# A change to a kernel

A Trainium2 kernel in Tile. Each change is traced through the code before it is run; then its result is given, and at the end why.

## The reference

~~~python
import jax
import jax.numpy as jnp
from jax import lax
import numpy as np
D_MODEL = 1024
BATCH = 1
SEQ = 256
DEPTH = 1
D_MIX = D_MODEL
D_POOL = D_MIX // 2
D_ATTN = D_MIX - D_POOL
POOL_WINDOWS = (2, 4, 8, 16)
N_POOL_GROUPS = len(POOL_WINDOWS)
POOL_GROUP_DIM = D_POOL // N_POOL_GROUPS
HEAD_DIM = 64
N_HEADS = D_ATTN // HEAD_DIM
DILATION_PAIRS = ((128, 1), (512, 4), (2048, 16))
Q_BLOCK = 128
D_PROJ_IN = D_POOL + 3 * D_ATTN
D_FF = 2816
N_MOD = 9
EPS = 1e-6
kernel_name = "hybrid_pool_dilated_attn_macaron_block"
def rmsnorm(x, g):
    xf = x.astype(jnp.float32)
    y = xf * lax.rsqrt(jnp.mean(xf * xf, axis=-1, keepdims=True) + EPS)
    return (y * g.astype(jnp.float32)).astype(x.dtype)
def modulate(n, shift, scale):
    return n * (1 + scale) + shift
def swiglu(n, w_gate, w_up, w_down):
    return (jax.nn.silu(n @ w_gate) * (n @ w_up)) @ w_down
def alibi_slopes(n_heads):
    return jnp.exp2(-8.0 * jnp.arange(1, n_heads + 1, dtype=jnp.float32) / n_heads)
def multiscale_pool(u, w_pool, pool_scale):
    B, S, C = u.shape
    uf = u.astype(jnp.float32)
    cs0 = jnp.pad(jnp.cumsum(uf, axis=1), ((0, 0), (1, 0), (0, 0)))
    t = jnp.arange(S)
    groups = []
    for g, w in enumerate(POOL_WINDOWS):
        sl = slice(g * POOL_GROUP_DIM, (g + 1) * POOL_GROUP_DIM)
        csg = cs0[..., sl]
        lower = jnp.pad(csg[:, :S + 1 - w], ((0, 0), (w - 1, 0), (0, 0)))
        count = jnp.minimum(t + 1, w).astype(jnp.float32)[None, :, None]
        mean = (csg[:, 1:] - lower) / count
        groups.append(mean - uf[..., sl])
    pooled = jnp.stack(groups, axis=2)
    y = jnp.einsum('bsgc,gcd->bsgd', pooled, w_pool.astype(jnp.float32)).reshape(B, S, C)
    return (y * pool_scale.astype(jnp.float32)).astype(u.dtype)
def dilated_attention(q, k, v):
    B, S, H, Dh = q.shape
    n_blk = S // Q_BLOCK
    slopes = alibi_slopes(H)
    scale = Dh ** -0.5
    def block(i):
        t0 = i * Q_BLOCK
        t = t0 + jnp.arange(Q_BLOCK)
        qb = lax.dynamic_slice_in_dim(q, t0, Q_BLOCK, axis=1).astype(jnp.float32) * scale
        mxs, dens, nums = [], [], []
        for window, dil in DILATION_PAIRS:
            dist = dil * jnp.arange(window // dil + 1)
            idx = t[:, None] - dist[None, :]
            valid = idx >= 0
            idx = jnp.maximum(idx, 0)
            kg = jnp.take(k, idx, axis=1).astype(jnp.float32)
            vg = jnp.take(v, idx, axis=1).astype(jnp.float32)
            s = jnp.einsum('bqhd,bqjhd->bqhj', qb, kg)
            s = s - slopes[:, None] * dist.astype(jnp.float32)[None, :]
            s = jnp.where(valid[None, :, None, :], s, -jnp.inf)
            mx = jnp.max(s, axis=-1)
            p = jnp.exp(s - mx[..., None])
            dens.append(jnp.sum(p, axis=-1))
            nums.append(jnp.einsum('bqhj,bqjhd->bqhd', p, vg))
            mxs.append(mx)
        m_all = jnp.stack(mxs)
        w_r = jnp.exp(m_all - jnp.max(m_all, axis=0))
        num = sum(w_r[r][..., None] * nums[r] for r in range(len(DILATION_PAIRS)))
        den = sum(w_r[r] * dens[r] for r in range(len(DILATION_PAIRS)))
        return (num / den[..., None]).astype(q.dtype)
    out = lax.map(block, jnp.arange(n_blk))
    return jnp.moveaxis(out, 0, 1).reshape(B, S, H, Dh)
def hybrid_mixer(n, w_in, w_pool, pool_scale, w_out):
    B, S, _ = n.shape
    z = n @ w_in
    u, q, k, v = jnp.split(z, [D_POOL, D_POOL + D_ATTN, D_POOL + 2 * D_ATTN], axis=-1)
    y_pool = multiscale_pool(u, w_pool, pool_scale)
    hs = (B, S, N_HEADS, HEAD_DIM)
    y_attn = dilated_attention(q.reshape(hs), k.reshape(hs), v.reshape(hs)).reshape(B, S, D_ATTN)
    return jnp.concatenate([y_pool, y_attn], axis=-1) @ w_out
def setup_inputs(seed: int = 0) -> dict:
    key = jax.random.key(seed)
    ks = jax.random.split(key, 20)
    f32 = jnp.float32
    L, D = DEPTH, D_MODEL
    def nrm(k, shape, fan_in, mult=1.0):
        return jax.random.normal(k, shape, f32) * (mult * fan_in ** -0.5)
    def gain(k, shape):
        return 1.0 + 0.05 * jax.random.normal(k, shape, f32)
    return {
        "x": jax.random.normal(ks[0], (BATCH, SEQ, D), f32),
        "c": jax.random.normal(ks[1], (BATCH, D), f32),
        "w_ada": nrm(ks[2], (L, D, N_MOD * D), D, 0.5),
        "b_ada": 0.02 * jax.random.normal(ks[3], (L, N_MOD * D), f32),
        "g_ffn1": gain(ks[4], (L, D)),
        "w1_gate": nrm(ks[5], (L, D, D_FF), D),
        "w1_up": nrm(ks[6], (L, D, D_FF), D),
        "w1_down": nrm(ks[7], (L, D_FF, D), D_FF),
        "g_mix": gain(ks[8], (L, D)),
        "w_in": nrm(ks[9], (L, D, D_PROJ_IN), D),
        "w_pool": nrm(ks[10], (L, N_POOL_GROUPS, POOL_GROUP_DIM, POOL_GROUP_DIM), POOL_GROUP_DIM),
        "pool_scale": gain(ks[11], (L, D_POOL)),
        "w_out": nrm(ks[12], (L, D_MIX, D), D_MIX),
        "g_ffn2": gain(ks[13], (L, D)),
        "w2_gate": nrm(ks[14], (L, D, D_FF), D),
        "w2_up": nrm(ks[15], (L, D, D_FF), D),
        "w2_down": nrm(ks[16], (L, D_FF, D), D_FF),
        "g_final": gain(ks[17], (D,)),
    }
def reference(x, c, w_ada, b_ada, g_ffn1, w1_gate, w1_up, w1_down, g_mix, w_in, w_pool,
              pool_scale, w_out, g_ffn2, w2_gate, w2_up, w2_down, g_final):
    h = x
    for l in range(DEPTH):
        mod = (jax.nn.silu(c) @ w_ada[l] + b_ada[l])[:, None, :]
        sh1, sc1, gt1, sh2, sc2, gt2, sh3, sc3, gt3 = jnp.split(mod, N_MOD, axis=-1)
        n = modulate(rmsnorm(h, g_ffn1[l]), sh1, sc1)
        h = h + 0.5 * gt1 * swiglu(n, w1_gate[l], w1_up[l], w1_down[l])
        n = modulate(rmsnorm(h, g_mix[l]), sh2, sc2)
        h = h + gt2 * hybrid_mixer(n, w_in[l], w_pool[l], pool_scale[l], w_out[l])
        n = modulate(rmsnorm(h, g_ffn2[l]), sh3, sc3)
        h = h + 0.5 * gt3 * swiglu(n, w2_gate[l], w2_up[l], w2_down[l])
    return rmsnorm(h, g_final)
_drawn_inputs = setup_inputs
def setup_inputs(seed=0):
    import zlib
    import numpy as np
    out = dict(_drawn_inputs(seed))
    spreads = {}
    factors = {'b_ada': 2.884, 'g_ffn1': 7.643, 'g_mix': 5.079, 'pool_scale': 5.448, 'g_ffn2': 7.552}
    for name, (base, spread) in spreads.items():
        noise = np.random.default_rng([zlib.crc32(name.encode()), seed]).standard_normal(out[name].shape)
        drawn = base * np.exp(spread * noise) if base else spread * noise
        out[name] = jnp.asarray(drawn.astype(out[name].dtype))
    for name, factor in factors.items():
        out[name] = (out[name] * factor).astype(out[name].dtype)
    return out
~~~

## The kernel

This version passes the check below. Lines that stand in the diff are not repeated here, as marked.

~~~python
from contextlib import ExitStack
import numpy as np
import concourse.bass as bass
import concourse.tile as tile
from concourse import mybir
from concourse.bass import ts
from concourse.masks import make_identity
from concourse._compat import with_exitstack
F32 = mybir.dt.float32
F32R = mybir.dt.float32r
AF = mybir.ActivationFunctionType
ALU = mybir.AluOpType
AX = mybir.AxisListType
P = 128
S = 256
NT = S // P
D = 1024
KD = D // P
DFF = 2816
NCH = DFF // 256
NMOD = 9
HEADS = 8
DH = 64
WINDOWS = (2, 4, 8, 16)
# ... lines 25 to 30 stand in the diff
    def both(sc, sh):
        return [("ada", (sc * KD + j, sh * KD + j)) for j in range(KD)]
    def ffn(f, first):
# ... lines 34 to 42 stand in the diff
            out.append(u)
            want = (i + 1) * len(extra) // len(main)
            out += extra[done:want]
            done = want
        return out
    order = []
# ... lines 49 to 55 stand in the diff
    order += weave(mix[:-1], third) + mix[-1:]
    order += weave(ffn(1, 0)[:-8], pairs(GT3)) + ffn(1, 0)[-8:]
    return order
def pack(inp):
    def f(name):
        return np.asarray(inp[name])
    adaT = f("w_ada")[0].T.reshape(NMOD * KD, P, D)
    gu, down = [], []
    for i in (1, 2):
        g = f(f"w{i}_gate")[0].reshape(KD, P, NCH, 256)
        u = f(f"w{i}_up")[0].reshape(KD, P, NCH, 256)
        gu.append(np.stack([g, u], axis=3))
        down.append(f(f"w{i}_down")[0].reshape(NCH, 2, P, D))
    win = f("w_in")[0].reshape(2, 4, P, 4, 512)
    wout = f("w_out")[0].reshape(4, 2, P, D)
    order = plan()
    w = np.empty((len(order), P, 2048), np.float32)
    for i, (kind, a) in enumerate(order):
        if kind == "ada":
            w[i].reshape(P, 2, D)[:] = adaT[list(a)].transpose(1, 0, 2)
        elif kind == "lead":
            w[i].reshape(P, LEAD, 2, 256)[:] = gu[a[0]][a[1], :, :LEAD]
        elif kind == "gu":
            w[i].reshape(P, 4, 2, 256)[:] = gu[a[0]][4 * a[2]:4 * a[2] + 4, :, a[1]].transpose(1, 0, 2, 3)
        elif kind == "down":
            w[i].reshape(P, 2, D)[:] = down[a[0]][a[1]].transpose(1, 0, 2)
        elif kind == "win":
            w[i].reshape(P, 4, 512)[:] = win[a[1], :, :, a[0]].transpose(1, 0, 2)
        else:
            w[i].reshape(P, 2, D)[:] = wout[a].transpose(1, 0, 2)
    vec = np.concatenate([
        f("b_ada")[0].reshape(NMOD * KD, P).T,
        f("g_ffn1")[0].reshape(KD, P).T,
        f("g_mix")[0].reshape(KD, P).T,
        f("g_ffn2")[0].reshape(KD, P).T,
        f("pool_scale")[0].reshape(4, P).T,
    ], axis=1)
    x = f("x")[0].reshape(NT, P, D).transpose(1, 0, 2).reshape(P, NT * D)
    wpool = f("w_pool")[0].transpose(1, 0, 2).reshape(P, 4 * P)
    return {
        "w": w, "vec": np.ascontiguousarray(vec), "x": np.ascontiguousarray(x),
        "c": np.ascontiguousarray(f("c")), "gf": np.ascontiguousarray(f("g_final")).reshape(1, D),
        "wpool": np.ascontiguousarray(wpool), "band": band(), "bias": bias_table(),
    }
def band():
    t = np.arange(S)
    out = np.zeros((P, 4, 2 * P + 16), np.float32)
    for g, win in enumerate(WINDOWS):
        cnt = np.minimum(t + 1, win).astype(np.float64)
        d = t[None, :] - t[:, None]
        b = np.where((d >= 0) & (d < win), 1.0 / cnt[None, :], 0.0) - (d == 0)
        out[:, g, :P + 16] = b[:P, :P + 16]
        out[:, g, P + 16:] = b[P:, P:]
    return out
def bias_table():
    d = P + np.arange(P)[:, None] - np.arange(S)[None, :]
    cnt = (d <= 128).astype(int) + (d % 4 == 0) + (d % 16 == 0)
    ok = (d >= 0) & (cnt > 0)
    out = np.empty((P, HEADS, S), np.float32)
    for h in range(HEADS):
        slope = 2.0 ** -(8.0 * (h + 1) / HEADS)
        out[:, h] = np.where(ok, np.log(np.maximum(cnt, 1)) - slope * d, -1e30)
    return out.reshape(P, HEADS * S)
@with_exitstack
def block_kernel(ctx, tc, w, vec, x, c, gf, wpool, bandd, biasd, out):
# ... lines 121 to 149 stand in the diff
        kind, a = order[i]
        raw = rawp.tile([P, 2048], F32, name=f"raw{i}", tag="raw")
        nc.sync.dma_start(raw, w[i])
        if kind == "ada":
            for s, m in enumerate(a):
# ... lines 155 to 200 stand in the diff
                a, s = acol[:, which * KD + j:which * KD + j + 1], mod[:, shm * KD + j:shm * KD + j + 1]
                if i % 2:
                    nc.scalar.activation(n32[:, i, :], pt[:, i, :], AF.Identity, bias=s, scale=a)
                else:
                    nc.vector.tensor_scalar(n32[:, i, :], pt[:, i, :], a, s, ALU.mult, ALU.add)
# ... lines 206 to 222 stand in the diff
            tmp = work.tile([P, 512], F32, name=f"res{tag}{t}{b}", tag="t2", bufs=3)
            nc.vector.tensor_tensor(tmp, accs[b], g[:, ts(b, 512)], ALU.mult)
            hs = h[:, t * D + b * 512:t * D + b * 512 + 512]
# ... lines 226 to 233 stand in the diff
            hi, lo = want("gu", (f, ci, hf))
            for k in range(4):
# ... lines 236 to 356 stand in the diff
            hi, lo = want("win", (ci, hf))
            for k in range(4):
# ... lines 359 to 380 stand in the diff
                                       ALU.mult, ALU.add)
        mx = work.tile([P, 2], F32, name=f"mx{hd}", tag="mx", bufs=4)
        den = work.tile([P, 2], F32, name=f"den{hd}", tag="den", bufs=4)
        rec = work.tile([P, 2], F32, name=f"rec{hd}", tag="rec", bufs=4)
        for t, sl in ((0, slice(0, P)), (1, slice(P, 3 * P))):
            nc.vector.tensor_reduce(mx[:, t:t + 1], p[:, sl], axis=AX.X, op=ALU.max, negate=True)
            nc.scalar.activation(p[:, sl], p[:, sl], AF.Exp, bias=mx[:, t:t + 1], accum_out=den[:, t:t + 1])
        nc.vector.reciprocal(rec, den)
        for t, sl in ((0, slice(0, P)), (1, slice(P, 3 * P))):
            nc.vector.tensor_scalar(p[:, sl], p[:, sl], rec[:, t:t + 1], None, ALU.mult)
        probs[hd] = p
    def heads_out(hp, v, y):
# ... lines 393 to 400 stand in the diff
        ps = psp.tile([P, S], F32, name=f"yt{hp}", tag="ps")
        for e in range(2):
            hd = 2 * hp + e
            o = slice(e * DH, e * DH + DH)
            mm(ps[o, :], v[0][:, ts(hd, DH)], pts[e][:, 0:S], start=True, stop=False)
            mm(ps[o, P:S], v[1][:, ts(hd, DH)], pts[e][:, S:384], start=False, stop=True)
        for t in range(NT):
            split(y[t][0][:, 4 + hp, :], y[t][1][:, 4 + hp, :], ps[:, ts(t, P)])
    def pool_group(g, u, y):
        ps = psp.tile([P, S], F32, name=f"po{g}", tag="ps")
# ... lines 411 to 417 stand in the diff
        sc = vecs[:, PS + g:PS + g + 1]
        for t in range(NT):
            yh, yl = y[t]
            nc.scalar.activation(yh[:, g, :], p2[:, ts(t, P)], AF.Copy, scale=sc)
            nc.vector.scalar_tensor_tensor(yl[:, g, :], p2[:, ts(t, P)], sc, yh[:, g, :].bitcast(F32),
                                           ALU.mult, ALU.subtract)
# ... lines 424 to 477 stand in the diff
    ps10 = ffn_chunk(1, 1, n3, 0)
    pr10 = swiglu(1, 1, 0, ps10)
    finish2(1)
    ps01 = ffn_chunk(1, 0, n3, 1)
    pr01 = swiglu(1, 0, 1, ps01)
    acc3 = new_acc("f1")
    hid = [hidden_t(1, 0, 0, pr00), hidden_t(1, 0, 1, pr01)]
    ps11 = ffn_chunk(1, 1, n3, 1)
# ... lines 486 to 502 stand in the diff
_OUTS = [((S, D), "float32")]
def kernel(**inputs):
    import concourse.bacc as _bacc
    from concourse.bass_utils import run_bass_kernel_spmd as _run
    packed = pack(inputs)
    nc = _bacc.Bacc("TRN2", target_bir_lowering=False, num_devices=1)
    arrays, args = {}, []
    for name in _INS:
        a = np.ascontiguousarray(packed[name])
        arrays[f"in_{name}_dram"] = a
        args.append(nc.dram_tensor(f"in_{name}_dram", a.shape, mybir.dt.from_np(a.dtype), kind="ExternalInput").ap())
    for i, (shape, dtype) in enumerate(_OUTS):
        dt = mybir.dt.from_np(np.dtype(dtype))
        args.append(nc.dram_tensor(f"out_{i}_dram", shape, dt, kind="ExternalOutput").ap())
    with tile.TileContext(nc) as tc:
        block_kernel(tc, *args)
    r = _run(nc, [arrays], core_ids=[0])
    return np.asarray(r.results[0]["out_0_dram"]).reshape(1, S, D)
~~~

## The check

Each version is built for the chip and then run in the instruction-level simulator with its race detector on. The run must end, and the outputs must be finite and agree with the reference within bounds. A version can fail by a data race, a semaphore race, a deadlock, NaN or inf, wrong values, a read of memory that it has not written, or a refusal by the build. The simulator fills memory that was never written with NaN and refuses most reads of bytes that still belong to an earlier tile. Tile gives a tile its slot at its first write; tiles of one tag take their slots in the order in which the code first writes them, while other ready work may be reordered; a deadlock over slots is found when the kernel is built.

## Change 1, to the kernel above

~~~diff
--- before.py
+++ after.py
@@ -25,6 +25,10 @@
 EPS = 1e-6
 SH1, SC1, GT1, SH2, SC2, GT2, SH3, SC3, GT3 = range(NMOD)
 LEAD = 4
+HOLD = 3
+AHEAD = 5
+URGENT = 400
+SPLITS = 2
 def plan():
     def pairs(m):
         return [("ada", (m * KD + 2 * i, m * KD + 2 * i + 1)) for i in range(KD // 2)]
@@ -34,9 +38,9 @@
         units = []
         for ci in range(first, NCH):
             units += [("gu", (f, ci, 0)), ("gu", (f, ci, 1))]
-            if ci > 0:
+            if 0 < ci < NCH - HOLD + 1:
                 units.append(("down", (f, ci - 1)))
-        return units + [("down", (f, NCH - 1))]
+        return units + [("down", (f, ci)) for ci in range(NCH - HOLD, NCH)]
     def weave(main, extra):
         out, done = [], 0
         for i, u in enumerate(main):
@@ -49,7 +53,8 @@
     lead = both(SC1, SH1)
     for j in range(KD):
         order += [lead[j], ("lead", (0, j))]
-    f1 = [("down", (0, ci)) for ci in range(LEAD - 1)] + ffn(0, LEAD)
+    f1 = ffn(0, LEAD)
+    f1 = f1[:2] + [("down", (0, ci)) for ci in range(LEAD - 1)] + f1[2:]
     third = both(SC3, SH3)
     order += weave(f1, pairs(GT1) + both(SC2, SH2) + pairs(GT2))
     mix = [("win", (ci, h)) for ci in (1, 2, 3, 0) for h in range(2)] + [("wout", i) for i in range(4)]
@@ -121,29 +126,41 @@
     nc = tc.nc
     order = plan()
     const = ctx.enter_context(tc.tile_pool(name="const", bufs=1))
-    rawp = ctx.enter_context(tc.tile_pool(name="rawp", bufs=5))
-    hip = ctx.enter_context(tc.tile_pool(name="hip", bufs=4))
-    lop = ctx.enter_context(tc.tile_pool(name="lop", bufs=4))
+    rawp = ctx.enter_context(tc.tile_pool(name="rawp", bufs=4))
+    hip = ctx.enter_context(tc.tile_pool(name="hip", bufs=5))
+    lop = ctx.enter_context(tc.tile_pool(name="lop", bufs=5))
     npool = ctx.enter_context(tc.tile_pool(name="npool", bufs=3))
-    mp = ctx.enter_context(tc.tile_pool(name="mp", bufs=4))
     work = ctx.enter_context(tc.tile_pool(name="work", bufs=2))
+    dram = ctx.enter_context(tc.tile_pool(name="dram", bufs=1, space=bass.MemoryType.DRAM))
     accp = ctx.enter_context(tc.tile_pool(name="accp", bufs=4, space=bass.MemoryType.PSUM))
     psp = ctx.enter_context(tc.tile_pool(name="psp", bufs=4, space=bass.MemoryType.PSUM))
     mm = nc.tensor.matmul
-    cb = const.tile([P, D], F32, name="cb")
-    nc.sync.dma_start(cb, c.to_broadcast([P, D]))
+    urgent = lambda: tc.high_priority(offset=URGENT)
+    ffn1_pool = tc.tile_pool(name="ffn1", bufs=1, reuse_waits="tile")
+    fp = [ffn1_pool.__enter__()]
+    h = const.tile([P, NT * D], F32, name="h")
+    crow = fp[0].tile([1, D], F32, name="crow")
     vecs = const.tile([P, vec.shape[1]], F32, name="vecs")
-    nc.sync.dma_start(vecs, vec)
-    h = const.tile([P, NT * D], F32, name="h")
+    nc.sync.dma_start(h[:, 0:D], x[:, 0:D])
+    nc.scalar.dma_start(crow, c)
+    nc.sync.dma_start(h[:, D:2 * D], x[:, D:2 * D])
+    nc.scalar.dma_start(vecs, vec)
     G1, GM, G2, PS = NMOD * KD, NMOD * KD + KD, NMOD * KD + 2 * KD, NMOD * KD + 3 * KD
     mod = const.tile([P, NMOD * KD], F32, name="mod")
     acol = const.tile([P, 3 * KD], F32, name="acol")
     ident = const.tile([P, P], F32, name="ident")
     make_identity(nc, ident)
+    wide = const.tile([P, P], F32, name="wide")
+    nc.vector.tensor_scalar(wide, ident, float(D) ** 0.5, None, ALU.mult)
     mhalf = const.tile([P, 1], F32, name="mhalf")
     nc.gpsimd.memset(mhalf, -0.5)
+    ones = const.tile([1, P], F32, name="ones")
+    nc.vector.memset(ones, 1.0)
+    cb = const.tile([P, D], F32, name="cb")
     pos = [0]
     ready = {}
+    done_mod = set()
+    place = {u: i for i, u in enumerate(order)}
     def fetch():
         i = pos[0]
         pos[0] += 1
@@ -155,46 +172,53 @@
                 junk = work.tile([P, D], mybir.dt.bfloat16, name=f"junk{m}", tag="junk", bufs=1)
                 nc.vector.tensor_tensor_reduce(
                     junk, raw[:, ts(s, D)], cb, 1.0, vecs[:, m:m + 1], ALU.mult, ALU.add, mod[:, m:m + 1])
-            return None
+                done_mod.add(m)
+            return
         hi = hip.tile([P, 2048], F32R, name=f"hi{i}", tag="hi")
         lo = lop.tile([P, 2048], F32R, name=f"lo{i}", tag="lo")
-        nc.scalar.copy(hi, raw)
-        nc.vector.tensor_tensor(lo, raw, hi.bitcast(F32), ALU.subtract)
+        parts = 4 if i == 1 else SPLITS
+        n = 2048 // parts
+        for s in range(parts):
+            nc.scalar.copy(hi[:, ts(s, n)], raw[:, ts(s, n)])
+            nc.vector.tensor_tensor(lo[:, ts(s, n)], raw[:, ts(s, n)], hi[:, ts(s, n)].bitcast(F32), ALU.subtract)
         ready[(kind, a)] = (hi, lo)
-        return hi
     def want(kind, a):
-        while (kind, a) not in ready:
+        i = place[(kind, a)]
+        n = sum(1 for k, _ in order[i + 1:pos[0]] if k != "ada") if pos[0] > i else -1
+        while pos[0] < len(order) and n < AHEAD:
+            n += order[pos[0]][0] != "ada"
             fetch()
         return ready[(kind, a)]
     def split(hi_ap, lo_ap, src):
         nc.scalar.copy(hi_ap, src)
         nc.vector.tensor_tensor(lo_ap, src, hi_ap.bitcast(F32), ALU.subtract)
-    def rstd_of(sums, tag):
+    def scaled_ident(t, tag):
+        ss = work.tile([P, 2], F32, name=f"ss{tag}", tag="ss")
+        for b in range(2):
+            sq = work.tile([P, 512], F32, name=f"sq{tag}{b}", tag="t2", bufs=3)
+            nc.scalar.activation(sq, h[:, t * D + b * 512:t * D + b * 512 + 512], AF.Square, accum_out=ss[:, b:b + 1])
         v = work.tile([P, 1], F32, name=f"v{tag}", tag="v")
-        nc.vector.tensor_scalar(v, sums, 1.0 / D, EPS, ALU.mult, ALU.add)
+        nc.vector.tensor_scalar(v, ss[:, 0:1], ss[:, 1:2], D * EPS, ALU.add, ALU.add)
         r = work.tile([P, 1], F32, name=f"r{tag}", tag="r")
         nc.gpsimd.tensor_tensor(r, v, mhalf, ALU.pow)
         return r
-    def square_sum(t, sq, tag):
-        ss = work.tile([P, 2], F32, name=f"ss{tag}", tag="ss")
-        for b in range(2):
-            nc.scalar.activation(sq[:, ts(b, 512)], h[:, t * D + b * 512:t * D + b * 512 + 512], AF.Square,
-                                 accum_out=ss[:, b:b + 1])
-        s1 = work.tile([P, 1], F32, name=f"s1{tag}", tag="s1")
-        nc.vector.tensor_tensor(s1, ss[:, 0:1], ss[:, 1:2], ALU.add)
-        return rstd_of(s1, tag)
+    def normed_t(t, r, b, tag):
+        dg = work.tile([P, P], F32, name=f"dg{tag}{b}", tag="dg")
+        if b == 0:
+            nc.vector.tensor_scalar(dg, wide, r, None, ALU.mult)
+            normed_t.dg = dg
+        pt = psp.tile([P, 4, P], F32, name=f"xt{tag}{b}", tag="ps")
+        for i in range(4):
+            mm(pt[:, i, :], h[:, t * D + (4 * b + i) * P:t * D + (4 * b + i + 1) * P], normed_t.dg, start=True, stop=True)
+        return pt
     def new_n(tag):
         return (npool.tile([P, KD, P], F32R, name=f"nh{tag}", tag="nh"),
                 npool.tile([P, KD, P], F32R, name=f"nl{tag}", tag="nl"))
     def norm_mod(t, which, shm, tag):
-        xs = mp.tile([P, D], F32, name=f"xs{tag}", tag="m")
-        r = square_sum(t, xs, tag)
-        nc.vector.tensor_scalar(xs, h[:, ts(t, D)], r, None, ALU.mult)
+        r = scaled_ident(t, tag)
         nh, nl = new_n(tag)
         for b in range(2):
-            pt = psp.tile([P, 4, P], F32, name=f"xt{tag}{b}", tag="ps")
-            for i in range(4):
-                nc.tensor.transpose(pt[:, i, :], xs[:, ts(4 * b + i, P)], ident)
+            pt = normed_t(t, r, b, tag)
             n32 = work.tile([P, 4, P], F32, name=f"n32{tag}{b}", tag="t2", bufs=3)
             for i in range(4):
                 j = 4 * b + i
@@ -206,17 +230,20 @@
             split(nh[:, 4 * b:4 * b + 4, :], nl[:, 4 * b:4 * b + 4, :], n32)
         return nh, nl
     def scale_cols(which, scm, goff, lo=0, hi=KD):
+        assert all(m * KD + j in done_mod for j in range(lo, hi) for m in (scm, scm - 1))
         nc.vector.scalar_tensor_tensor(
             acol[:, which * KD + lo:which * KD + hi], mod[:, scm * KD + lo:scm * KD + hi], 1.0,
             vecs[:, goff + lo:goff + hi], ALU.add, ALU.mult)
     def gate_rows(gtm, factor):
-        g = mp.tile([P, D], F32, name=f"gt{gtm}", tag="gt", bufs=1)
-        for b in range(2):
-            pt = psp.tile([P, 4, P], F32, name=f"gp{gtm}{b}", tag="ps")
-            for i in range(4):
-                j = gtm * KD + 4 * b + i
-                nc.tensor.transpose(pt[:, i, :], mod[:, j:j + 1].to_broadcast([P, P]), ident)
-            nc.scalar.activation(g[:, ts(b, 512)], pt.rearrange("p a b -> p (a b)"), AF.Copy, scale=factor)
+        assert all(gtm * KD + j in done_mod for j in range(KD))
+        pt = psp.tile([KD, P], F32, name=f"gp{gtm}", tag="ps")
+        nc.tensor.transpose(pt, mod[:, ts(gtm, KD)], ident)
+        sb = work.tile([KD, P], F32, name=f"gs{gtm}", tag="gs", bufs=1)
+        nc.scalar.activation(sb, pt, AF.Copy, scale=factor)
+        d = dram.tile([KD, P], F32, name=f"gd{gtm}", tag=f"gd{gtm}")
+        nc.scalar.dma_start(d, sb)
+        g = work.tile([P, D], F32, name=f"gt{gtm}", tag="gt", bufs=1)
+        nc.scalar.dma_start(g, d.rearrange("(o a) b -> o (a b)", o=1).to_broadcast([P, D]))
         return g
     def residual(t, accs, g, tag):
         for b in range(2):
@@ -226,8 +253,8 @@
             nc.vector.tensor_tensor(hs, hs, tmp, ALU.add)
     def gemm(ps, nh, nl, k, whi, wlo, first, last):
         mm(ps, nh[:, k, :], whi, start=first, stop=False)
-        mm(ps, nh[:, k, :], wlo, start=False, stop=False)
-        mm(ps, nl[:, k, :], whi, start=False, stop=last)
+        mm(ps, nl[:, k, :], whi, start=False, stop=False)
+        mm(ps, nh[:, k, :], wlo, start=False, stop=last)
     def ffn_chunk(f, ci, n, t):
         ps = psp.tile([P, 512], F32, name=f"gu{f}_{ci}_{t}", tag="ps")
         for hf in range(2):
@@ -236,121 +263,121 @@
                 gemm(ps, n[t][0], n[t][1], 4 * hf + k, hi[:, ts(k, 512)], lo[:, ts(k, 512)],
                      hf == 0 and k == 0, hf == 1 and k == 3)
         return ps
-    def swiglu(f, ci, t, ps):
-        sg = fp[0].tile([P, 256], F32, name=f"sg{f}_{ci}_{t}", tag="sg", bufs=2)
-        nc.scalar.activation(sg, ps[:, 0:256], AF.Silu)
-        pr = fp[0].tile([P, 256], F32, name=f"pr{f}_{ci}_{t}", tag="pr", bufs=4)
-        nc.vector.tensor_tensor(pr, sg, ps[:, 256:512], ALU.mult)
+    def swiglu(f, ci, t, ps, tag="pr", bufs=4):
+        with urgent():
+            sg = fp[0].tile([P, 256], F32, name=f"sg{f}_{ci}_{t}", tag="sg", bufs=2)
+            nc.scalar.activation(sg, ps[:, 0:256], AF.Silu)
+            pr = fp[0].tile([P, 256], F32, name=f"pr{f}_{ci}_{t}", tag=tag, bufs=bufs)
+            nc.vector.tensor_tensor(pr, sg, ps[:, 256:512], ALU.mult)
         return pr
     def hidden_t(f, ci, t, pr):
         pt = psp.tile([P, 2, P], F32, name=f"ht{f}_{ci}_{t}", tag="ps")
         for i in range(2):
             nc.tensor.transpose(pt[:, i, :], pr[:, ts(i, P)], ident)
-        hh = fp[0].tile([P, 2, P], F32R, name=f"hh{f}_{ci}_{t}", tag="hh", bufs=3)
-        hl = fp[0].tile([P, 2, P], F32R, name=f"hl{f}_{ci}_{t}", tag="hl", bufs=3)
-        split(hh, hl, pt)
+        hh = fp[0].tile([P, 2, P], F32R, name=f"hh{f}_{ci}_{t}", tag="hh", bufs=6)
+        hl = fp[0].tile([P, 2, P], F32R, name=f"hl{f}_{ci}_{t}", tag="hl", bufs=6)
+        with urgent():
+            split(hh, hl, pt)
         return hh, hl
-    def down(f, ci, t, hid, accs):
+    def down(f, ci, t, hid, accs, banks=(0, 1)):
         hi, lo = want("down", (f, ci))
         hh, hl = hid
         for k in range(2):
             first, last = ci == 0 and k == 0, ci == NCH - 1 and k == 1
-            for b in range(2):
-                mm(accs[b], hh[:, k, :], hi[:, k * D + b * 512:k * D + b * 512 + 512], start=first, stop=False)
-            for b in range(2):
-                mm(accs[b], hh[:, k, :], lo[:, k * D + b * 512:k * D + b * 512 + 512], start=False, stop=False)
-            for b in range(2):
-                mm(accs[b], hl[:, k, :], hi[:, k * D + b * 512:k * D + b * 512 + 512], start=False, stop=last)
+            for (a, ww, st, sp) in ((hh, hi, first, False), (hl, hi, False, False), (hh, lo, False, last)):
+                for b in banks:
+                    mm(accs[b], a[:, k, :], ww[:, k * D + b * 512:k * D + b * 512 + 512], start=st, stop=sp)
     def new_acc(tag):
         return [[accp.tile([P, 512], F32, name=f"acc{tag}{t}{b}", tag="acc") for b in range(2)] for t in range(NT)]
-    def ffn_rest(f, ci0, n, prev, accs, finish, pending=()):
-        for ci in range(ci0, NCH - 1):
+    def ffn_rest(f, ci0, n, prev, accs, finish, gate):
+        hid = {}
+        for ci in range(ci0, NCH):
             ps0 = ffn_chunk(f, ci, n, 0)
             pr0 = swiglu(f, ci, 0, ps0)
-            hid = [hidden_t(f, ci - 1, t, prev[t]) for t in range(NT)] if prev else None
+            hid[ci - 1] = [hidden_t(f, ci - 1, t, prev[t]) for t in range(NT)]
             ps1 = ffn_chunk(f, ci, n, 1)
             pr1 = swiglu(f, ci, 1, ps1)
-            if hid:
+            if ci - 1 < NCH - HOLD:
                 for t in range(NT):
-                    down(f, ci - 1, t, hid[t], accs[t])
+                    down(f, ci - 1, t, hid[ci - 1][t], accs[t])
             prev = [pr0, pr1]
-        ci = NCH - 1
-        ps0 = ffn_chunk(f, ci, n, 0)
-        pr0 = swiglu(f, ci, 0, ps0)
-        hid = [hidden_t(f, ci - 1, t, prev[t]) for t in range(NT)]
-        down(f, ci - 1, 0, hid[0], accs[0])
-        hid0 = hidden_t(f, ci, 0, pr0)
-        down(f, ci, 0, hid0, accs[0])
-        ps1 = ffn_chunk(f, ci, n, 1)
-        pr1 = swiglu(f, ci, 1, ps1)
-        finish(0)
-        down(f, ci - 1, 1, hid[1], accs[1])
-        hid1 = hidden_t(f, ci, 1, pr1)
-        down(f, ci, 1, hid1, accs[1])
-    nc.scalar.activation(cb, cb, AF.Silu)
-    fetch()
-    nc.sync.dma_start(h, x)
-    xT = [mp.tile([P, 4, S], F32, name=f"xT{b}", tag="m") for b in range(2)]
+            if ci == NCH - 2:
+                gate()
+        last = range(NCH - HOLD, NCH)
+        hid[NCH - 1] = []
+        for t in range(NT):
+            for ci in last:
+                if ci == NCH - 1:
+                    hid[ci].append(hidden_t(f, ci, t, prev[t]))
+                if t == 0:
+                    down(f, ci, t, hid[ci][t], accs[t])
+            if t == 1:
+                for b in range(2):
+                    for ci in last:
+                        down(f, ci, t, hid[ci][t], accs[t], (b,))
+            if t == 0:
+                finish(0)
+    for b in range(2):
+        pc = psp.tile([P, 512], F32, name=f"pc{b}", tag="ps")
+        mm(pc, ones, crow[:, ts(b, 512)], start=True, stop=True)
+        nc.scalar.activation(cb[:, ts(b, 512)], pc, AF.Silu)
+    xT = fp[0].tile([P, KD, S], F32, name="xT")
     for t in range(NT):
-        xs = mp.tile([P, D], F32, name=f"xsx{t}", tag="m")
-        r = square_sum(t, xs, f"x{t}")
-        nc.vector.tensor_scalar(xs, h[:, ts(t, D)], r, None, ALU.mult)
+        r = scaled_ident(t, f"x{t}")
         for b in range(2):
-            pt = psp.tile([P, 4, P], F32, name=f"xt{t}{b}", tag="ps")
-            for i in range(4):
-                nc.tensor.transpose(pt[:, i, :], xs[:, ts(4 * b + i, P)], ident)
-            (nc.scalar.copy if b else nc.vector.tensor_copy)(xT[b][:, :, ts(t, P)], pt)
-    fp = [None]
-    ffn1_pool = tc.tile_pool(name="ffn1", bufs=1)
-    fp[0] = ffn1_pool.__enter__()
+            pt = normed_t(t, r, b, f"x{t}")
+            (nc.scalar.copy if b else nc.vector.tensor_copy)(xT[:, 4 * b:4 * b + 4, ts(t, P)], pt)
     n1 = [new_n(f"a{t}") for t in range(NT)]
     lead = [[(psp if t else accp).tile([P, 512], F32, name=f"ld{t}{ci}", tag="ps" if t else "acc")
              for t in range(NT)] for ci in range(LEAD)]
     for j in range(KD):
         hi, lo = want("lead", (0, j))
-        scale_cols(0, SC1, G1, j, j + 1)
-        n32 = work.tile([P, S], F32, name=f"n32a{j}", tag="t2", bufs=3)
-        nc.vector.tensor_scalar(n32, xT[j // 4][:, j % 4, :], acol[:, j:j + 1], mod[:, SH1 * KD + j:SH1 * KD + j + 1],
-                                ALU.mult, ALU.add)
-        for t in range(NT):
-            nh, nl = n1[t]
-            split(nh[:, j, :], nl[:, j, :], n32[:, ts(t, P)])
-        for t in range(NT):
-            nh, nl = n1[t]
-            for ci in range(LEAD):
-                gemm(lead[ci][t], nh, nl, j, hi[:, ts(ci, 512)], lo[:, ts(ci, 512)], j == 0, j == KD - 1)
-    prs = []
-    for ci in range(LEAD):
-        row = []
-        for t in range(NT):
-            sg = fp[0].tile([P, 256], F32, name=f"sgl{ci}{t}", tag="sg", bufs=2)
-            nc.scalar.activation(sg, lead[ci][t][:, 0:256], AF.Silu)
-            pr = fp[0].tile([P, 256], F32, name=f"prl{ci}{t}", tag="prl", bufs=8)
-            nc.vector.tensor_tensor(pr, sg, lead[ci][t][:, 256:512], ALU.mult)
-            row.append(pr)
-        prs.append(row)
-    acc = new_acc("f0")
-    for ci in range(LEAD - 1):
-        hid = [hidden_t(0, ci, t, prs[ci][t]) for t in range(NT)]
-        for t in range(NT):
-            down(0, ci, t, hid[t], acc[t])
+        with urgent():
+            scale_cols(0, SC1, G1, j, j + 1)
+            n32 = work.tile([P, S], F32, name=f"n32a{j}", tag="t2", bufs=3)
+            nc.scalar.activation(n32, xT[:, j, :], AF.Identity, bias=mod[:, SH1 * KD + j:SH1 * KD + j + 1],
+                                 scale=acol[:, j:j + 1])
+            for t in range(NT):
+                nh, nl = n1[t]
+                split(nh[:, j, :], nl[:, j, :], n32[:, ts(t, P)])
+        passes = ((0, hi), (1, hi), (0, lo))
+        items = [(ci, t) for ci in range(LEAD) for t in range(NT)]
+        if j < KD - 1:
+            steps = [(p, it) for p in range(3) for it in items]
+        else:
+            steps = [(p, it) for it in items for p in range(3)]
+        for p, (ci, t) in steps:
+            a, ww = passes[p]
+            mm(lead[ci][t], n1[t][a][:, j, :], ww[:, ts(ci, 512)], start=j == 0 and p == 0, stop=j == KD - 1 and p == 2)
+    prs = [[swiglu(0, ci, t, lead[ci][t], "prl", 8) for t in range(NT)] for ci in range(LEAD)]
     nm = {}
     def finish1(t):
-        if t == 0:
-            nm["g"] = gate_rows(GT1, 0.5)
-            scale_cols(1, SC2, GM)
-        residual(t, acc[t], nm["g"], "a")
-        nm[t] = norm_mod(t, 1, SH2, f"b{t}")
-    ffn_rest(0, LEAD, n1, prs[LEAD - 1], acc, finish1)
+        with urgent():
+            if t == 0:
+                scale_cols(1, SC2, GM)
+            residual(t, acc[t], nm["g"], "a")
+            nm[t] = norm_mod(t, 1, SH2, f"b{t}")
+    ps40 = ffn_chunk(0, LEAD, n1, 0)
+    pr40 = swiglu(0, LEAD, 0, ps40)
+    hids = [[hidden_t(0, ci, t, prs[ci][t]) for t in range(NT)] for ci in range(2)]
+    ps41 = ffn_chunk(0, LEAD, n1, 1)
+    pr41 = swiglu(0, LEAD, 1, ps41)
+    acc = new_acc("f0")
+    for ci in range(LEAD):
+        if ci > 1:
+            hids.append([hidden_t(0, ci, t, prs[ci][t]) for t in range(NT)])
+        for t in range(NT):
+            down(0, ci, t, hids[ci][t], acc[t])
+    ffn_rest(0, LEAD + 1, n1, [pr40, pr41], acc, finish1, lambda: nm.update(g=gate_rows(GT1, 0.5)))
     ffn1_pool.__exit__(None, None, None)
-    mix_pool = tc.tile_pool(name="mix", bufs=1)
+    mix_pool = tc.tile_pool(name="mix", bufs=1, reuse_waits="tile")
     xp = mix_pool.__enter__()
     bias = xp.tile([P, HEADS * S], F32, name="bias")
-    bands = xp.tile([P, 4, 272], F32, name="bands")
+    bands = xp.tile([P, 4, 2 * P + 16], F32, name="bands")
     wp = xp.tile([P, 4 * P], F32, name="wp")
-    nc.sync.dma_start(bias, biasd)
-    nc.sync.dma_start(bands, bandd)
-    nc.sync.dma_start(wp, wpool)
+    nc.scalar.dma_start(bias, biasd)
+    nc.scalar.dma_start(bands, bandd)
+    nc.scalar.dma_start(wp, wpool)
     def zchunk(ci, t, tag):
         ps = accp.tile([P, 512], F32, name=f"zp{ci}{t}", tag="acc")
         for hf in range(2):
@@ -359,22 +386,23 @@
                 gemm(ps, nm[t][0], nm[t][1], 4 * hf + k, hi[:, ts(k, 512)], lo[:, ts(k, 512)],
                      hf == 0 and k == 0, hf == 1 and k == 3)
         z = xp.tile([P, 512], F32, name=f"z{ci}{t}", tag=f"z{tag}", bufs=2)
-        (nc.vector.tensor_copy if t else nc.scalar.copy)(z, ps)
+        with urgent():
+            (nc.vector.tensor_copy if t else nc.scalar.copy)(z, ps)
         return z
     def heads_t(z, dst, t, tag):
         pt = psp.tile([P, 4, P], F32, name=f"qt{tag}{t}", tag="ps")
         for i in range(4):
             nc.tensor.transpose(pt[:, i, :], z[:, ts(i, P)], ident)
         (nc.vector.tensor_copy if t else nc.scalar.copy)(dst[:, :, ts(t, P)], pt)
-    qT = mp.tile([P, 4, S], F32, name="qT", tag="m")
-    kT = mp.tile([P, 4, S], F32, name="kT", tag="m")
+    qT = xp.tile([P, 4, S], F32, name="qT")
+    kT = xp.tile([P, 4, S], F32, name="kT")
     probs = {}
     def scores(hd):
         hp, o = hd // 2, (hd % 2) * DH
         ps = psp.tile([P, 384], F32, name=f"sc{hd}", tag="ps")
         mm(ps[:, 0:P], qT[o:o + DH, hp, 0:P], kT[o:o + DH, hp, 0:P], start=True, stop=True)
         mm(ps[:, P:3 * P], qT[o:o + DH, hp, P:S], kT[o:o + DH, hp, :], start=True, stop=True)
-        p = xp.tile([P, 384], F32, name=f"p{hd}", tag="p", bufs=4)
+        p = xp.tile([P, 384], F32, name=f"p{hd}", tag="p", bufs=3)
         nc.vector.scalar_tensor_tensor(p[:, 0:P], ps[:, 0:P], DH ** -0.5, bias[:, hd * S + P:hd * S + S],
                                        ALU.mult, ALU.add)
         nc.vector.scalar_tensor_tensor(p[:, P:3 * P], ps[:, P:3 * P], DH ** -0.5, bias[:, ts(hd, S)],
@@ -393,8 +421,8 @@
         pts = []
         for hd in (2 * hp, 2 * hp + 1):
             pt = psp.tile([P, 3, P], F32, name=f"pt{hd}", tag="ps")
-            for i, blk in enumerate((0, 1, 2)):
-                nc.tensor.transpose(pt[:, i, :], probs[hd][:, ts(blk, P)], ident)
+            for i in range(3):
+                nc.tensor.transpose(pt[:, i, :], probs[hd][:, ts(i, P)], ident)
             sb = xp.tile([P, 384], F32, name=f"pts{hd}", tag="pts", bufs=2)
             (nc.vector.tensor_copy if hd % 2 else nc.scalar.copy)(sb, pt.rearrange("p a b -> p (a b)"))
             pts.append(sb)
@@ -411,7 +439,7 @@
         mm(ps[:, 0:P], u[0][:, ts(g, P)], bands[:, g, 0:P], start=True, stop=True)
         mm(ps[:, P:S], u[1][:, ts(g, P)], bands[:, g, P + 16:], start=True, stop=False)
         mm(ps[:, P:P + 16], u[0][:, ts(g, P)], bands[:, g, P:P + 16], start=False, stop=True)
-        pl = xp.tile([P, S], F32, name=f"pl{g}", tag="pl", bufs=2)
+        pl = xp.tile([P, S], F32, name=f"pl{g}", tag="pl", bufs=1)
         nc.scalar.copy(pl, ps)
         p2 = psp.tile([P, S], F32, name=f"pw{g}", tag="ps")
         mm(p2, wp[:, ts(g, P)], pl, start=True, stop=True)
@@ -424,54 +452,58 @@
     q0 = zchunk(1, 0, "t")
     k0 = zchunk(2, 0, "t")
     finish1(1)
-    heads_t(q0, qT, 0, "q")
-    heads_t(k0, kT, 0, "k")
+    with urgent():
+        heads_t(q0, qT, 0, "q")
+        heads_t(k0, kT, 0, "k")
     q1 = zchunk(1, 1, "t")
     k1 = zchunk(2, 1, "t")
     v0 = zchunk(3, 0, "v")
-    heads_t(q1, qT, 1, "q")
-    heads_t(k1, kT, 1, "k")
-    for hd in range(2):
-        scores(hd)
+    with urgent():
+        heads_t(q1, qT, 1, "q")
+        heads_t(k1, kT, 1, "k")
+        for hd in range(4):
+            scores(hd)
     v1 = zchunk(3, 1, "v")
-    for hd in range(2, 4):
-        scores(hd)
     y = [new_n(f"y{t}") for t in range(NT)]
     v = (v0, v1)
     u0 = zchunk(0, 0, "u")
-    heads_out(0, v, y)
-    for hd in range(4, 6):
-        scores(hd)
+    with urgent():
+        heads_out(0, v, y)
+        for hd in range(4, 6):
+            scores(hd)
+        heads_out(1, v, y)
+        for hd in range(6, 8):
+            scores(hd)
     u1 = zchunk(0, 1, "u")
-    heads_out(1, v, y)
-    for hd in range(6, 8):
-        scores(hd)
-    for g in range(4):
-        pool_group(g, (u0, u1), y)
+    with urgent():
+        for g in range(4):
+            pool_group(g, (u0, u1), y)
     heads_out(2, v, y)
     heads_out(3, v, y)
     acc2 = new_acc("m")
-    def wout(t):
+    def wout(t, banks):
         for i in range(4):
             hi, lo = want("wout", i)
             yh, yl = y[t]
             for kk in range(2):
                 k = 2 * i + kk
-                for (a, ww, st, sp) in ((yh, hi, k == 0, False), (yh, lo, False, False), (yl, hi, False, k == KD - 1)):
-                    for b in range(2):
+                for (a, ww, st, sp) in ((yh, hi, k == 0, False), (yl, hi, False, False), (yh, lo, False, k == KD - 1)):
+                    for b in banks:
                         mm(acc2[t][b], a[:, k, :], ww[:, kk * D + b * 512:kk * D + b * 512 + 512], start=st, stop=sp)
     n3 = {}
     def finish2(t):
-        if t == 0:
-            nm["g2"] = gate_rows(GT2, 1.0)
-            scale_cols(2, SC3, G2)
-        residual(t, acc2[t], nm["g2"], "m")
-        n3[t] = norm_mod(t, 2, SH3, f"c{t}")
-    wout(0)
+        with urgent():
+            if t == 0:
+                scale_cols(2, SC3, G2)
+            residual(t, acc2[t], nm["g2"], "m")
+            n3[t] = norm_mod(t, 2, SH3, f"c{t}")
+    nm["g2"] = gate_rows(GT2, 1.0)
+    wout(0, (0, 1))
     finish2(0)
-    wout(1)
+    wout(1, (0,))
+    wout(1, (1,))
     mix_pool.__exit__(None, None, None)
-    ffn2_pool = tc.tile_pool(name="ffn2", bufs=1)
+    ffn2_pool = tc.tile_pool(name="ffn2", bufs=1, reuse_waits="tile")
     fp[0] = ffn2_pool.__enter__()
     ps00 = ffn_chunk(1, 0, n3, 0)
     pr00 = swiglu(1, 0, 0, ps00)
@@ -486,17 +518,23 @@
     pr11 = swiglu(1, 1, 1, ps11)
     for t in range(NT):
         down(1, 0, t, hid[t], acc3[t])
-    gfb = mp.tile([P, D], F32, name="gfb", tag="m")
+    gfb = fp[0].tile([P, D], F32, name="gfb")
+    nc.scalar.dma_start(gfb, gf.to_broadcast([P, D]))
     def finish3(t):
-        if t == 0:
-            nm["g3"] = gate_rows(GT3, 0.5)
-            nc.sync.dma_start(gfb, gf.to_broadcast([P, D]))
-        residual(t, acc3[t], nm["g3"], "f")
-        o = mp.tile([P, D], F32, name=f"o{t}", tag="m")
-        r = square_sum(t, o, f"o{t}")
-        nc.vector.scalar_tensor_tensor(o, h[:, ts(t, D)], r, gfb, ALU.mult, ALU.mult)
-        nc.sync.dma_start(out[t * P:(t + 1) * P, :], o)
-    ffn_rest(1, 2, n3, [pr10, pr11], acc3, finish3)
+        with urgent():
+            residual(t, acc3[t], nm["g3"], "f")
+            r = scaled_ident(t, f"o{t}")
+            o = fp[0].tile([P, D], F32, name=f"o{t}", tag="o", bufs=2)
+            rr = work.tile([P, 1], F32, name=f"rr{t}", tag="rr")
+            nc.vector.tensor_scalar(rr, r, float(D) ** 0.5, None, ALU.mult)
+            for b in range(2):
+                sl = ts(b, 512)
+                nc.vector.tensor_tensor(o[:, sl], h[:, t * D + b * 512:t * D + b * 512 + 512], gfb[:, sl], ALU.mult)
+            nc.vector.tensor_scalar(o[:, 0:512], o[:, 0:512], rr, None, ALU.mult)
+            nc.sync.dma_start(out[t * P:(t + 1) * P, 0:512], o[:, 0:512])
+            nc.scalar.activation(o[:, 512:D], o[:, 512:D], AF.Copy, scale=rr)
+            nc.scalar.dma_start(out[t * P:(t + 1) * P, 512:D], o[:, 512:D])
+    ffn_rest(1, 2, n3, [pr10, pr11], acc3, finish3, lambda: nm.update(g3=gate_rows(GT3, 0.5)))
     finish3(1)
     ffn2_pool.__exit__(None, None, None)
 _INS = ["w", "vec", "x", "c", "gf", "wpool", "band", "bias"]
~~~

### Trace

1. Hunks in order.
 - Constants: HOLD=3, AHEAD=5, URGENT, SPLITS.
 - `plan`: the last three downs move to the end of each FFN, and lead downs 0..2 go after the first gu pair.
 - Pools: raw 5→4, hi/lo 4→5, `mp` gone, `dram` added, `ffn1` opened early.
 - Loads: `h` in halves, `crow`, `wide`, `ones`, `cb`.
 - `fetch`/`want`: split copies and lookahead.
 - Norms: a diagonal matmul replaces scale plus transpose (tags `dg`, `ps`, `t2`).
 - `gate_rows`: one transpose, then a DRAM bounce (`gs`, `gd*`, `gt`).
 - `gemm`, `down`, lead loop: pass order. `hh`/`hl` become 6 slots, and `ffn_rest` holds three hiddens.
 - Mix: `qT`, `kT` in `xp`, `p` 4→3, `pl` 2→1, scores regrouped, `wout` by bank.
 - `finish3`: output in halves.

2. Does the stream order match the uses? `ffn(0, 4)` gives gu4a, gu4b, down 3, gu5a, gu5b, down 4 and so on to down 7 (ci=8, since `ci < 9`), then gu9, gu10, downs 8, 9, 10. With downs 0..2 inserted at index 2, use is gu4, downs 0..3, gu5, down 4. In `ffn_rest`, ci=8 uses down 7 (7 < 8), and ci=9 and 10 use none. The orders agree.

3. `want`: the first call has i=1, pos=0, n=-1. The loop fetches until n=5: six lead units with their ada units, so hi0..hi4 hold five slots and hi5 waits for hi0. Does hi0 wait for hi5? Its last readers are the j=0 matmuls, which need `xT`, `mod` 0/8 and `acol`, none of which waits for hi5. They do not need hi5, and other ready work may pass a tile waiting for its slot. At j=1 one more unit is fetched. No cycle here.

4. Tail of FFN 1: downs 8, 9, 10 are read for t=0 and again for t=1, so three slots stay held; two win units take the rest, and further win units wait for down 8. The t=1 downs need hid[8..10][1] and their accumulators, no win unit. `finish1(0)` needs GT1, SC2, SH2. The f1 main list has 25 units with 16 ada units woven in, all before the win units, so no ada sits behind a blocked raw slot. In the mixer, win 1 and 2 are read for both t (four slots) and win (3,0) takes the fifth. The four wout units are held through `wout(1, (1,))`, with one gu beyond, and the SC3/SH3 ada units precede the last wout. Closed.

5. Asserts: lead j is preceded by its ada pair, so `scale_cols(0, ..)` holds. GT1 comes first among the extras and is fetched before ci=9. GT3 is woven before the last eight units of the second FFN (down 7, gu9, gu10, downs 8..10), also before the gate at ci=9. GT2 precedes wout. All hold.

6. `hh`/`hl`: at the start, hids for ci 0 and 1 take four slots and ci 2 two more; ci 3 is written after down 0 is emitted. At the tail hid 8, 9, 10 for two t make six tiles for six slots. `pr` in FFN 2: pr00, pr10, pr01, pr11 fill four; the next takes pr00's, whose `hidden_t` is already emitted. `prl` has eight tiles for eight slots. Closed.

7. `p` has three slots while four scores are emitted before `heads_out(0)`. Does p3 hang? p3 waits for p0, released by the transposes into pt0. In tag `ps`, sc3 holds one of four banks, and pt0, pt1, yt0 use the other three. pt0 needs only p0. So p0 is released and p3 proceeds. p5 waits for p2, freed by pt2 after sc5; the same form. p7 waits for p4, freed by pt4 after the pool groups, with sc7 holding one bank and po/pw rotating in three. The pool groups need u0, u1 and y, not p7. The y1 slot needs b0's release, after u0, whose chunk does not read probabilities. No cycle. `pl` with one slot: pl1 waits for pw0's matmul, already emitted.

8. Norm arithmetic: `dg` = sqrt(D)·r on the diagonal. The Trainium skill on the TensorEngine gives lhsT.T @ rhs, so `pt[m,n] = h[n,m]·sqrt(D)·r_n`, with r = (ss0+ss1+D·EPS)^-0.5. That equals x/sqrt(mean+EPS). `dg` is written at b=0 and reused at b=1; the b=1 `dg` tile is never written or read, hence takes no slot. Four start matmuls share a bank but accumulate nothing later, so clearing bits costs nothing. `finish3` multiplies by sqrt(D) through `rr`. Values agree.

9. `cb`: `ones` [1,128] and `crow` [1,512] slices give K=1 broadcast into one bank; Silu writes both halves of `cb` before the first fetch's reduce in code. `crow` is loaded on the scalar queue into a pool tile, so Tile orders it.

10. `gate_rows`: transpose of `mod[:, 8 cols]` gives [8,128], row j = chunk j. Scaled by ScalarE into `gs`, stored to `gd`, read as one 1024-long row and broadcast to 128 partitions: column j·128+p = mod[p, j]. The store must land before the load. The Trainium skill on DMA says one queue does not order this and that the completion semaphore must be waited on; `d` is a pool tile, so Tile tracks the write and read and emits that wait. DMA never touches PSUM here. `gt` with one slot: GT2's load follows the last residual read of GT1. Closed.

11. Accumulation flags. Lead: `j == 0 and p == 0` starts each bank once, and the last is j=7, p=2, reached last per item. `down`: start at ci=0,k=0 per bank, stop at the third pass of ci=10,k=1, including when banks are taken singly. `wout`: k=0 starts, k=7's `yh, lo` stops. `new_acc` for f0 reuses the lead banks after swiglu reads them. Closed.

12. Space in bytes, small tiles padded to 32.
 - const 14656: 8192+416+288+96+512+512+32+512+4096.
 - raw 32768, hi 40960, lo 40960.
 - npool 24576.
 - work 14464: t2 6144, junk 2048, dg 1024, gs 512, gt 4096, small 640.
 - Sum 168384.
 - Mix 43776: 8192+4352+2048+12288+4096+4096+4608+3072+1024.
 - Total 212160.

 The Trainium skill on SBUF leaves about 208 KiB, so about 700 bytes remain. ffn1: 4096+2048+4096+8192+12288+8192 = 38912, which is smaller; ffn2 is smaller again. It fits, narrowly.

13. npool has three slots: b1 takes a0's, y0 a1's, y1 b0's after u0, c0 b1's after u1, c1 y0's after `wout(0)`. Each release is emitted before the need. The mix and ffn2 pools reuse bytes of closed pools; how `reuse_waits="tile"` waits is not shown in the printed code, so that stays a residual risk, as does `high_priority`.

14. Forecast: no fault found. The riskiest new access is the write of p3 into a slot p0 still holds; it closes through `nc.tensor.transpose(pt[:, i, :], probs[hd][:, ts(i, P)], ident)`, which needs no later tile. Next is the margin of about 700 bytes. A pass is expected.

Verdict before the run: it passes the check (chance of passing: 80 in 100).

### Result

The version passed the check.

## Why change 1 passed

A near version produced NaN or inf:

~~~text
NonfiniteError: gp8_2896 has 768 nan elements, 75%
~~~

From that version to this one:

~~~diff
--- before.py
+++ after.py
@@ -160,4 +160,5 @@
     pos = [0]
     ready = {}
+    done_mod = set()
     place = {u: i for i, u in enumerate(order)}
     def fetch():
@@ -172,4 +173,5 @@
                 nc.vector.tensor_tensor_reduce(
                     junk, raw[:, ts(s, D)], cb, 1.0, vecs[:, m:m + 1], ALU.mult, ALU.add, mod[:, m:m + 1])
+                done_mod.add(m)
             return
         hi = hip.tile([P, 2048], F32R, name=f"hi{i}", tag="hi")
@@ -229,8 +231,10 @@
         return nh, nl
     def scale_cols(which, scm, goff, lo=0, hi=KD):
+        assert all(m * KD + j in done_mod for j in range(lo, hi) for m in (scm, scm - 1))
         nc.vector.scalar_tensor_tensor(
             acol[:, which * KD + lo:which * KD + hi], mod[:, scm * KD + lo:scm * KD + hi], 1.0,
             vecs[:, goff + lo:goff + hi], ALU.add, ALU.mult)
     def gate_rows(gtm, factor):
+        assert all(gtm * KD + j in done_mod for j in range(KD))
         pt = psp.tile([KD, P], F32, name=f"gp{gtm}", tag="ps")
         nc.tensor.transpose(pt, mod[:, ts(gtm, KD)], ident)
@@ -286,5 +290,5 @@
     def new_acc(tag):
         return [[accp.tile([P, 512], F32, name=f"acc{tag}{t}{b}", tag="acc") for b in range(2)] for t in range(NT)]
-    def ffn_rest(f, ci0, n, prev, accs, finish):
+    def ffn_rest(f, ci0, n, prev, accs, finish, gate):
         hid = {}
         for ci in range(ci0, NCH):
@@ -298,4 +302,6 @@
                     down(f, ci - 1, t, hid[ci - 1][t], accs[t])
             prev = [pr0, pr1]
+            if ci == NCH - 2:
+                gate()
         last = range(NCH - HOLD, NCH)
         hid[NCH - 1] = []
@@ -363,6 +369,5 @@
         for t in range(NT):
             down(0, ci, t, hids[ci][t], acc[t])
-    nm["g"] = gate_rows(GT1, 0.5)
-    ffn_rest(0, LEAD + 1, n1, [pr40, pr41], acc, finish1)
+    ffn_rest(0, LEAD + 1, n1, [pr40, pr41], acc, finish1, lambda: nm.update(g=gate_rows(GT1, 0.5)))
     ffn1_pool.__exit__(None, None, None)
     mix_pool = tc.tile_pool(name="mix", bufs=1, reuse_waits="tile")
@@ -516,5 +521,4 @@
     gfb = fp[0].tile([P, D], F32, name="gfb")
     nc.scalar.dma_start(gfb, gf.to_broadcast([P, D]))
-    nm["g3"] = gate_rows(GT3, 0.5)
     def finish3(t):
         with urgent():
@@ -531,5 +535,5 @@
             nc.scalar.activation(o[:, 512:D], o[:, 512:D], AF.Copy, scale=rr)
             nc.scalar.dma_start(out[t * P:(t + 1) * P, 512:D], o[:, 512:D])
-    ffn_rest(1, 2, n3, [pr10, pr11], acc3, finish3)
+    ffn_rest(1, 2, n3, [pr10, pr11], acc3, finish3, lambda: nm.update(g3=gate_rows(GT3, 0.5)))
     finish3(1)
     ffn2_pool.__exit__(None, None, None)
~~~

The fragile place is when `mod` columns become written. `gate_rows` transposes eight of them at once, and each is written only when `fetch` reaches its ada unit. Code order counts: a read emitted before the write cannot depend on it.

The near version called `gate_rows(GT3, 0.5)` after `down(1, 0, ...)`. GT3 is 8, so `gp8` is that transpose: [8,128], 1024 elements. The four GT3 pairs are woven after main units 7, 13, 19 and 25 of the second FFN. `down(1, 0)` is the fifth unit, and `AHEAD = 5` fetches through the tenth, so one pair had been fetched. Two columns were written and six were not: 6 × 128 = 768 NaN, 75%, exactly the message.

This version calls `gate()` at `if ci == NCH - 2:`, after the second `ffn_chunk` with ci=9. Its `gu` units are the 27th and 28th of 33, and the fourth pair follows the 25th, so all eight columns are written first. The assert in `gate_rows` would stop an early call during tracing.

The deciding rule, that a read must be emitted after its write, follows from the code; that unwritten memory is NaN is a rule of the simulator. On a chip such a read would take stale bytes (not run).

The trace in hindsight. The forecast was right. Step 5 decided it: it set each gate against the stream order and found GT3 woven "before the last eight units", with the gate at ci=9. It did not count how far the lookahead has fetched at an earlier call, which is what the near version got wrong, and the closing step named p3 as the riskiest access instead. The byte totals recount to 168384, 43776 and 212160, leaving about 700. The pass settles the slot doubts of steps 3, 4 and 7, the space margin of step 12, and, for this run, step 13's doubt about `reuse_waits="tile"`, which rested on builder behaviour not printed.

To carry over. When a change moves a reader of columns filled by a lookahead stream, count which stream units have been fetched at that call in code order, and compare with the last unit that writes those columns.
